# A change to a kernel

A Trainium2 kernel in Tile. Each change is traced through the code before it is run; then its result is given, and at the end why.

## The inputs

From the reference program:

~~~python
D_MODEL = 1024
BATCH = 1
SEQ = 512
DEPTH = 2
GRID_W = 64
CTX_LEN = 256
N_BRANCH = 3
N_MOD = 6
ATTN_HEADS = D_MODEL // 256
ATTN_HD = 64
ATTN_VD = 2 * ATTN_HD
ATTN_W = ATTN_HEADS * ATTN_VD
QBLOCK = 128
ROPE_BASE = 10000.0
ROPE_AXIS_DIM = ATTN_HD // 2
ROPE_FREQS = ROPE_AXIS_DIM // 2
LAMBDA_INIT_BASE = 0.8
LAMBDA_INIT_AMP = 0.6
LAMBDA_INIT_RATE = 0.3
POOL_WINDOWS = (2, 4, 8, 16)
POOL_GROUPS = len(POOL_WINDOWS)
POOL_W = D_MODEL // 2
POOL_GC = POOL_W // POOL_GROUPS
HYENA_W = D_MODEL // 2
HYENA_ORDER = 2
HYENA_SHORT = 3
HYENA_BANDS = 16
HYENA_EMB = 2 * HYENA_BANDS + 1
HYENA_FFN = 64
HYENA_FAST_DECAY = 0.3
HYENA_SLOW_DECAY = 1.5
HYENA_TARGET = 1e-2
FFN_HIDDEN = -(-(8 * D_MODEL) // (3 * 256)) * 256
Q0 = 0
K0 = Q0 + ATTN_W
V0 = K0 + ATTN_W
P0 = V0 + ATTN_W
H0 = P0 + POOL_W
G0 = H0 + (HYENA_ORDER + 1) * HYENA_W
IN_W = G0 + N_BRANCH * D_MODEL
EPS = 1e-6
kernel_name = 'hybrid_diffattn_pool_hyena_dit'
~~~

The reference program's inputs, by name, type and shape:

~~~text
x: float32 [1, 512, 1024]
c: float32 [1, 1024]
ctx: float32 [1, 256, 1024]
c_ctx: float32 [1024]
w_mod: float32 [2, 1024, 6144]
b_mod: float32 [2, 6144]
norm1_g: float32 [2, 1024]
norm2_g: float32 [2, 1024]
w_in: float32 [2, 1024, 6656]
lam_qk: float32 [2, 4, 64]
subln_g: float32 [2, 128]
w_attn_o: float32 [2, 512, 1024]
w_pool: float32 [2, 4, 128, 128]
pool_scale: float32 [2, 512]
w_pool_o: float32 [2, 512, 1024]
w_short: float32 [2, 3, 1536]
b_short: float32 [2, 1536]
hf_w1: float32 [2, 33, 64]
hf_b1: float32 [2, 64]
hf_freq1: float32 [2, 64]
hf_w2: float32 [2, 64, 64]
hf_b2: float32 [2, 64]
hf_freq2: float32 [2, 64]
hf_w3: float32 [2, 64, 2048]
hy_bias: float32 [2, 2, 512]
w_hy_o: float32 [2, 512, 1024]
w_out: float32 [2, 1024, 1024]
w_ffn_in: float32 [2, 1024, 5632]
w_ffn_out: float32 [2, 2816, 1024]
final_g: float32 [1024]
~~~

## The kernel

This version passes the check below. Parts that the changes do not touch are left out, as marked.

~~~python
import math
from contextlib import ExitStack
import numpy as np
import concourse.bass as bass
import concourse.tile as tile
from concourse import mybir
from concourse._compat import with_exitstack
F32 = mybir.dt.float32
F32R = mybir.dt.float32r
AF = mybir.ActivationFunctionType
ALU = mybir.AluOpType
AX = mybir.AxisListType
P = 128
D = 1024
L = 512
C = 256
T = L + C
KD = 8
FH = 22
HEADS = 4
EPS = 1e-6
WIN = (2, 4, 8, 16)
PADC = 8
MAGIC = 12582912.0
INV2PI = 0.15915494309189535
PI_LO = 3.1415925
C1 = 6.28125
C2 = 0.0019340515136718750
C3 = 1.2556660135463881e-06
R_N1, R_N2, R_BM, R_SUB, R_PS, R_WS, R_BS, R_HF = 0, 8, 16, 64, 65, 69, 105, 117
NCOL = 121
FFN_PARTS = ((6,6,5,5), (8, 7, 7))
GF = (((2, 2, 2), (0, 0, 0), (2, 2, 1), (0, 0, 0), (2, 2, 1), (0, 0, 0), (2, 2, 1), (0, 0, 0)),
      ((2, 2, 1), (2, 2, 1), (2, 2, 1), (5, 2, 0)))
GF0 = (3, 2)
def constants():
# ... lines 37 to 41 left out
    ang = s[:, None] * w[None, :]
    c["dft"] = np.stack([np.cos(ang), -np.sin(ang)], 1).astype(f)
    ang = w[:, None] * (s[None, :] + 128)
    c["idft"] = np.stack([np.cos(ang) / 128.0, -np.sin(ang) / 128.0], 1).astype(f)
    sg = np.where(s % 2 == 0, 1.0, -1.0)
    c["sgn"] = np.stack([sg, -sg], 1).astype(f)
    inv = (f(1.0) / (f(10000.0) ** (np.arange(16, dtype=f) * f(2.0) / f(32.0)))).astype(f)
    tok = np.arange(L)
    pos = np.stack([(tok // 64).astype(f), (tok % 64).astype(f)], 0)
    rope = np.zeros((P, 2, L), f)
    for p in range(P):
# ... lines 53 to 64 left out
    for n, base in ((L, 0), (C, L)):
        t01 = np.linspace(0.0, 1.0, n, dtype=np.float64).astype(f)
        tr = np.arange(n, dtype=f)
        an = (f(2.0 * math.pi) * tr)[:, None] * bands[None, :] / f(n)
        zz = np.concatenate([t01[:, None], np.cos(an), np.sin(an)], -1).astype(f)
        ex = np.exp(-t01[:, None] * deltas[None, :]).astype(f)
        nb = n // P
        z[:, 0, base:base + n] = zz.T
        for b in range(nb):
            t = 128 * (b + 1) - np.arange(P)
            z[:, 1, base + 128 * b:base + 128 * (b + 1)] = zz[np.minimum(t, n - 1)].T
        for m in range(-nb, nb):
            if m >= 0:
                v = ex[128 * m:128 * (m + 1)]
            else:
                t = 128 * (-m) - np.arange(P)
                v = np.where((t < n)[:, None], ex[np.minimum(t, n - 1)], 0.0)
            i = m + nb
            dec[q0 + i // 2, :, i % 2, :] = v
        q0 += nb
    c["zt"] = z
    c["dec"] = np.ascontiguousarray(dec.reshape(6, P, 2, 4, P).transpose(0, 3, 1, 2, 4))
    edge = np.ones((4, 2, 8), f)
    for g, wd in enumerate(WIN):
        hf = wd // 2
        for i in range(hf):
            edge[g, 0, i] = wd / (i + hf)
            edge[g, 1, i] = wd / (2 * hf - i) if i else 1.0
    c["edge"] = np.broadcast_to(edge.reshape(1, 64), (P, 64)).copy()
    return c
def layouts(inp):
    d = {}
    x = np.concatenate([inp["x"][0], inp["ctx"][0]], 0)
    d["ht"] = np.ascontiguousarray(x.T).reshape(KD, P, T)
    d["cc"] = np.ascontiguousarray(np.stack([inp["c"][0], inp["c_ctx"]], -1).reshape(KD, P, 2).transpose(1, 0, 2))
    cols = np.empty((2, P, NCOL), np.float32)
    for l in range(2):
        for r, n in ((R_N1, "norm1_g"), (R_N2, "norm2_g"), (R_BM, "b_mod"), (R_SUB, "subln_g"),
                     (R_PS, "pool_scale"), (R_WS, "w_short"), (R_BS, "b_short")):
            v = inp[n][l].reshape(-1, P)
            cols[l, :, r:r + v.shape[0]] = v.T
        for i, n in enumerate(("hf_b1", "hf_freq1", "hf_b2", "hf_freq2")):
            cols[l, 0:64, R_HF + i] = inp[n][l]
            cols[l, 64:128, R_HF + i] = inp[n][l]
    d["cols"] = cols
    def tiles(w, n):
        k, m = w.shape[1] // P, w.shape[2] // n
        return np.ascontiguousarray(w.reshape(-1, k, P, m, n).transpose(0, 3, 2, 1, 4)).reshape(-1, m, P, k * n)
    d["w_mod_first"] = tiles(inp["w_mod"][0:1, :, 0:2 * D], P)
    d["w_in"] = tiles(inp["w_in"], P)
    d["w_out"] = tiles(inp["w_out"], P)
    d["w_ffn_in"] = tiles(inp["w_ffn_in"], P)
    d["w_ffn_out"] = tiles(inp["w_ffn_out"], P)
    for n in ("w_attn_o", "w_pool_o", "w_hy_o"):
        d[n] = tiles(inp[n], 2 * P)
    for n in ("x", "ctx", "w_mod", "lam_qk", "w_pool", "hf_w1", "hf_w2", "hf_w3", "hy_bias", "final_g"):
        d[n] = np.ascontiguousarray(inp[n])
    return d
@with_exitstack
def build(ctx: ExitStack, tc: tile.TileContext, io: dict, out: bass.AP, dbg=None):
    nc = tc.nc
    V, A, PE, SP, G = nc.vector, nc.scalar, nc.tensor, nc.sync, nc.gpsimd
    cst = ctx.enter_context(tc.tile_pool(name="cst", bufs=1))
    sm = ctx.enter_context(tc.tile_pool(name="sm", bufs=4))
    wp = ctx.enter_context(tc.tile_pool(name="wp", bufs=2))
    keep = ctx.enter_context(tc.tile_pool(name="keep", bufs=1))
    dr = ctx.enter_context(tc.tile_pool(name="dr", bufs=1, space=bass.MemoryType.DRAM))
    uid = [0]
    def nm(s):
        uid[0] += 1
        return f"{s}{uid[0]}"
    ph, tg = {}, {}
    def half(side, name, **tags):
        shut(side)
        st = ExitStack()
        pool = st.enter_context(tc.tile_pool(name=f"{name}_{side}", bufs=1, reuse_waits="tile", side=side))
        ph[side] = (st, tags)
        for t, (size, cnt) in tags.items():
            assert t not in tg, t
            tg[t] = (pool, size, cnt)
            pool.tile([P, size // 4], F32, tag=t, name=nm("first"), bufs=cnt)
    def shut(side):
        if side in ph:
            st, tags = ph.pop(side)
            for t in tags:
                del tg[t]
            st.close()
    def PT(tag, n, shape, dt=F32):
        pool, size, cnt = tg[tag]
        assert int(np.prod(shape[1:])) * 4 <= size, (tag, n, shape)
        return pool.tile(shape, dt, tag=tag, name=nm(n), bufs=cnt)
    def TA(n, dt=F32R, shape=None):
        return keep.tile(shape or [P, T], dt, tag="a", name=nm(n), bufs=16)
    def TH(n, dt=F32):
        return keep.tile([P, T], dt, tag="h", name=nm(n), bufs=8)
    def TP(n, dt=F32, shape=None):
        return PT("p", n, shape or [P, min(tg["p"][1] // 4, T)], dt)
    def TB(n, dt=F32, shape=None):
        return PT("b", n, shape or [P, 512], dt)
    def FB(tag, n, dt=F32, shape=None):
        return PT(tag if tag in tg else "b", n, shape or [P, 512], dt)
    def SM(n, w, bufs=4):
        return sm.tile([P, w], F32, tag=f"sm{w}x{bufs}", name=nm(n), bufs=bufs)
    def CT(n, shape, dt=F32):
        return cst.tile(shape, dt, tag=n, name=n)
    ps = {}
    def open_psum(layer):
        st = ExitStack()
        ps["pool"] = st.enter_context(tc.tile_pool(name=f"ps{layer}", bufs=4, space=bass.MemoryType.PSUM, reuse_waits="tile"))
        ps["layer"] = layer
        return st
    def PX(n="x"):
        return ps["pool"].tile([P, 512], F32, tag="x", name=nm(n), bufs=4)
    LAT, CTX = (0, L), (L, C)
    HALF = ((0, 256), (256, 256))
    class Acc:
        def __init__(self, rng):
            self.rng = rng
            if ps["layer"] == 0:
                t = ps["pool"].tile([P, 1024], F32, tag="d", name=nm("d"), bufs=2)
                self.aps = [t[:, c:c + n] for c, n in rng]
                end = rng[-1][0] + rng[-1][1]
                self.whole = [(t[:, rng[0][0]:end], rng[0][0], end - rng[0][0])]
            else:
                t = ps["pool"].tile([P, 512], F32, tag="d", name=nm("d"), bufs=4)
                self.aps = [t[:, c:c + n] if c < L else PX("dx")[:, 0:n] for c, n in rng]
                self.whole = [(a, c, n) for a, (c, n) in zip(self.aps, rng)]
        def segs(self):
            return [(a, c, n) for a, (c, n) in zip(self.aps, self.rng)]
        def pieces(self):
            return self.whole
    def split_to(hi, lo, src):
        A.copy(hi, src)
        V.tensor_tensor(out=lo, in0=src, in1=hi.bitcast(F32), op=ALU.subtract)
    ahead = [0]
    def units(src, K, mts, xs, rng, evict):
        per = 2 if K <= 4 else 1
        def step(m):
            n = K * per * P
            raw = wp.tile([P, 1024], F32, tag="wr", name=nm("wr"), bufs=3)
            SP.dma_start(out=raw[:, 0:n], in_=src(m))
            wh = wp.tile([P, 1024], F32R, tag="wh", name=nm("wh"), bufs=2)
            wl = wp.tile([P, 1024], F32R, tag="wl", name=nm("wl"), bufs=2)
            with tc.high_priority(offset=ahead[0]):
                split_to(wh[:, 0:n], wl[:, 0:n], raw[:, 0:n])
            x = xs() if callable(xs) else xs
            for j in range(per):
                acc = Acc(rng)
                for k in range(K):
                    for pi, (w, xi) in enumerate(((wh, 0), (wh, 1), (wl, 0))):
                        c0 = (k * per + j) * P
                        for o, c, nn in acc.segs():
                            PE.matmul(o, w[:, c0:c0 + P], x[k][xi][:, c:c + nn],
                                      start=(k == 0 and pi == 0), stop=(k == K - 1 and pi == 2))
                evict(m + j, acc)
        return [lambda m=m: step(m) for m in mts]
    def rstd(src, n, inv_n, name):
        t = SM(name + "t", n)
        V.tensor_scalar(out=t[:], in0=src, scalar1=inv_n, scalar2=EPS, op0=ALU.mult, op1=ALU.add)
        s = SM(name + "s", n)
        A.activation(s[:], t[:], AF.Sqrt)
        r = SM(name + "r", n)
        V.reciprocal(r[:], s[:])
        q = SM(name + "q", n)
        V.tensor_tensor(out=q[:], in0=r[:], in1=r[:], op=ALU.mult)
        V.tensor_tensor(out=q[:], in0=q[:], in1=t[:], op=ALU.mult)
        V.tensor_scalar(out=q[:], in0=q[:], scalar1=-0.5, scalar2=1.5, op0=ALU.mult, op1=ALU.add)
        r2 = SM(name + "z", n)
        V.tensor_tensor(out=r2[:], in0=r[:], in1=q[:], op=ALU.mult)
        return r2
    def spread(r, j0, n):
        dg = TB("dg")
        for j in range(n):
            V.tensor_scalar(out=dg[:, j * P:(j + 1) * P], in0=ident[:], scalar1=r[:, j0 + j:j0 + j + 1],
                            scalar2=None, op0=ALU.mult)
        o = PX("sp")
        PE.matmul(o[:, 0:n * P], ones[:], dg[:, 0:n * P], start=True, stop=True)
        return o[:, 0:n * P]
    def sumsq_add(st, hk, c0, n):
        cs = slice(c0, c0 + n)
        if c0 not in st:
            st[c0] = keep.tile([P, L], F32, tag="ssq", name=nm("ssq"), bufs=2)
            A.activation(st[c0][:, 0:n], hk[:, cs], AF.Square)
        else:
            sq = TB("sq")
            A.activation(sq[:, 0:n], hk[:, cs], AF.Square)
            V.tensor_tensor(out=st[c0][:, 0:n], in0=st[c0][:, 0:n], in1=sq[:, 0:n], op=ALU.add)
    def stats(src, n):
        o = PX("st")
        for j in range(n):
            PE.matmul(o[:, j:j + 1], src[:, j * P:(j + 1) * P], ones[:, 0:1], start=True, stop=True)
        return o[:, 0:n]
    def norm_steps(hs, st, rng, g, sh, a):
# ... lines 258 to 260 left out
        b = spread(r, 0, n // P)
        cs = slice(c0, c0 + n)
        for k in range(KD):
            yield
            if len(a) <= k:
                a.append((TA("ah"), TA("al")))
            hi, lo = a[k]
            t = TB("nt")
# ... lines 269 to 271 left out
            V.scalar_tensor_tensor(out=lo[:, cs], in0=t[:, 0:n], scalar=sh[s][:, k:k + 1],
                                   in1=hi[:, cs].bitcast(F32), op0=ALU.add, op1=ALU.subtract)
    norms = []
    def norm_more(n=1):
        while n and norms:
            try:
                next(norms[0])
                n -= 1
            except StopIteration:
                norms.pop(0)
    cols = [CT(f"cols{l}", [P, NCOL]) for l in range(2)]
    mods = [CT(f"mod{l}", [P, 48, 2]) for l in range(2)]
    cact = CT("cact", [P, 8, 2])
    def first_norm(hs, more):
        o = PX("mo")
        ov = o[:, 0:16].rearrange("p (m v) -> p m v", v=2)
        acc = [[TB("ma") for _ in range(2)] for _ in range(2)]
        big = PT("kl", "xt", [P, 3, 1024])
        xt = [big[:, i] for i in range(3)] + [PT("u", "xt", [P, 1024])[:] for _ in range(2)]
        xt.append(PT("kc", "xt", [P, 1024])[:])
        ss = SM("ss", 24, bufs=1)
        sr = SM("sr", 6)
        for i in range(8):
            if i == 0:
# ... lines 296 to 299 left out
            for h in range(2):
                SP.dma_start(out=hv[h][:], in_=io["w_mod_first"][0, 8 + i, :, h * 512:(h + 1) * 512])
            src = io["w_mod"][0][i * P:(i + 1) * P, 0:1024]
            if i < 7:
                t = PT("y", "wm", [P, 1024]) if i < 4 else wp.tile([P, 1024], F32, tag="wr", name=nm("wr"), bufs=3)
# ... lines 305 to 313 left out
            for v in range(2):
                for h in range(2):
# ... lines 316 to 318 left out
                    else:
                        V.scalar_tensor_tensor(out=acc[v][h][:], in0=rows[h], scalar=cact[:, i, v:v + 1],
                                               in1=acc[v][h][:], op0=ALU.mult, op1=ALU.add)
            if i == 0:
                for j in range(6):
                    sq = ps["pool"].tile([P, 1024], F32, tag="d", name=nm("d"), bufs=2)
                    for q in range(4):
                        qs = slice(q * 256, q * 256 + 256)
                        A.activation(sq[:, qs], xt[j][:, qs], AF.Square, accum_out=ss[:, j * 4 + q:j * 4 + q + 1])
            if i == 0:
                V.tensor_reduce(out=sr[:], in_=ss[:].rearrange("p (j q) -> p j q", q=4), axis=AX.X, op=ALU.add)
                r = rstd(sr[:], 6, 1.0 / D, "n")
                for j in range(6):
# ... lines 332 to 339 left out
        for v in range(2):
            for m in range(8):
                PE.matmul(o[:, 16 + v * 8 + m:17 + v * 8 + m], acc[v][m // 4][:, (m % 4) * P:(m % 4 + 1) * P],
                          ones[:, 0:1], start=True, stop=True)
        for v in range(2):
            V.tensor_tensor(out=mods[0][:, 8:16, v], in0=ov[:, :, v], in1=cols[0][:, R_BM + 8:R_BM + 16],
                            op=ALU.add)
            V.tensor_tensor(out=mods[0][:, 0:8, v], in0=o[:, 16 + v * 8:24 + v * 8],
                            in1=cols[0][:, R_BM:R_BM + 8], op=ALU.add)
        g, sh = norm_cols(0, 0, 2)
        a = []
        for k in range(8):
            hi, lo = TA("ah"), TA("al")
            for s, (c0, n) in enumerate((LAT, CTX)):
                cs = slice(c0, c0 + n)
                A.activation(hi[:, cs], hs[k][:, cs], AF.Identity, scale=g[s][:, k:k + 1], bias=sh[s][:, k:k + 1])
                V.tensor_scalar(out=hs[k][:, cs], in0=hs[k][:, cs], scalar1=g[s][:, k:k + 1],
                                scalar2=sh[s][:, k:k + 1], op0=ALU.mult, op1=ALU.add)
                V.tensor_tensor(out=lo[:, cs], in0=hs[k][:, cs], in1=hi[:, cs].bitcast(F32), op=ALU.subtract)
            a.append((hi, lo))
        return a
    def mod_steps(l, n, nv):
        for hf in range(2):
            acc = [(FB("fl", "ma") if "aw" not in tg else TH("ma")) for _ in range(nv)]
            for k in range(8):
                raw = FB("fx", "mr")
                SP.dma_start(out=raw[:], in_=io["w_mod"][l][k * P:(k + 1) * P,
                                                           n * 1024 + hf * 512:n * 1024 + (hf + 1) * 512])
                for v in range(nv):
                    sc = cact[:, k, v:v + 1]
                    ac = acc[v][:, 0:512]
                    if k == 0:
                        V.tensor_scalar(out=ac, in0=raw[:], scalar1=sc, scalar2=None, op0=ALU.mult)
                    else:
                        V.scalar_tensor_tensor(out=ac, in0=raw[:], scalar=sc, in1=ac, op0=ALU.mult, op1=ALU.add)
                if k < 7:
                    yield False, nv
            o = PX("mo")
            for v in range(nv):
                for m in range(4):
                    PE.matmul(o[:, v * 4 + m:v * 4 + m + 1], acc[v][:, m * P:(m + 1) * P], ones[:, 0:1],
                              start=True, stop=True)
            m0 = n * 8 + hf * 4
            for v in range(nv):
                V.tensor_tensor(out=mods[l][:, m0:m0 + 4, v], in0=o[:, v * 4:v * 4 + 4],
                                in1=cols[l][:, R_BM + m0:R_BM + m0 + 4], op=ALU.add)
            yield True, nv
    background = []
    whole = [True]
    def step():
        while background:
            try:
                whole[0], cost = next(background[0])
                return cost
            except StopIteration:
                background.pop(0)
        return None
    def pump(n=1):
        while n > 0:
            c = step()
            if c is None:
                return
            n -= c
    def settle():
        while not whole[0]:
            step()
    def finish(n=0):
        while len(background) > n and step() is not None:
            pass
    def norm_cols(l, which, nv):
        sc = 1 if which == 0 else 4
        r = R_N1 if which == 0 else R_N2
        g, sh = [], []
        for v in range(nv):
            t = CT(nm(f"g{l}{which}{v}"), [P, 8])
            V.scalar_tensor_tensor(out=t[:], in0=mods[l][:, sc * 8:sc * 8 + 8, v], scalar=1.0,
                                   in1=cols[l][:, r:r + 8], op0=ALU.add, op1=ALU.mult)
            s = CT(nm(f"s{l}{which}{v}"), [P, 8])
            V.tensor_copy(s[:], mods[l][:, (sc - 1) * 8:sc * 8, v])
            g.append(t)
            sh.append(s)
        return g, sh
    psum = open_psum(0)
    half("left", "hyena0", mh=(3072, 2), w=(4096, 1), fm=(3072, 4), kl=(14336, 1))
    half("right", "hyena0", kc=(6144, 1), u=(6144, 2), y=(4096, 4), b=(2048, 10))
    SP.dma_start(out=cact[:], in_=io["cc"])
    SP.dma_start(out=cols[0][:], in_=io["cols"][0])
    ident = CT("ident", [P, P])
    SP.dma_start(out=ident[:], in_=io["ident"])
    ones = CT("ones", [P, P])
    V.memset(ones[:], 1.0)
    A.activation(cact[:], cact[:], AF.Silu)
    dfth, dftl, idfth, idftl = (CT(n, [P, 2, P], F32R) for n in ("dfth", "dftl", "idfth", "idftl"))
    idft = CT("idft", [P, 2, P])
    sgn = CT("sgn", [P, 2])
    def transforms():
        dft = TB("dftraw")
        SP.dma_start(out=dft[:, 0:256], in_=io["dft"].rearrange("p r f -> p (r f)"))
        SP.dma_start(out=idft[:], in_=io["idft"])
        SP.dma_start(out=sgn[:], in_=io["sgn"])
        split_to(dfth[:].rearrange("p r f -> p (r f)"), dftl[:].rearrange("p r f -> p (r f)"), dft[:, 0:256])
        split_to(idfth[:], idftl[:], idft[:])
    def sin_of(dst, src, b, f):
        w = src.shape[1]
        x, t = FB("fx", "sx")[:, 0:w], FB("fx", "sn")[:, 0:w]
        V.tensor_scalar(out=x, in0=src, scalar1=b, scalar2=f, op0=ALU.add, op1=ALU.mult)
        V.tensor_scalar(out=t, in0=x, scalar1=INV2PI, scalar2=MAGIC, op0=ALU.mult, op1=ALU.add)
        V.tensor_scalar(out=t, in0=t, scalar1=-MAGIC, scalar2=None, op0=ALU.add)
        for cc in (C1, C2, C3):
            V.scalar_tensor_tensor(out=x, in0=t, scalar=-cc, in1=x, op0=ALU.mult, op1=ALU.add)
        V.tensor_scalar(out=x, in0=x, scalar1=PI_LO, scalar2=-PI_LO, op0=ALU.min, op1=ALU.max)
        A.activation(dst, x, AF.Sin)
    def mlp_steps(l, res):
        W = T if l == 0 else L
        rng = [LAT, CTX] if l == 0 else [LAT]
        z = [FB("fx", "z", F32, [P, W]) if l else PT("fm", "z", [P, W]) for _ in range(2)]
        for d in range(2):
            SP.dma_start(out=z[d][0:33, 0:W], in_=io["zt"][:, d, 0:W])
        w12 = FB("fx", "w12", shape=[P, 2, 64])
        SP.dma_start(out=w12[0:33, 0, :], in_=io["hf_w1"][l])
        SP.dma_start(out=w12[0:64, 1, :], in_=io["hf_w2"][l])
        SP.dma_start(out=w12[64:128, 1, :], in_=io["hf_w2"][l])
        w3 = PT("w", "w3", [P, 2, 512])
        cl = cols[l]
        yield False, 0
        h = z
        for i in range(2):
            acc = [(PX("ml")[:, 0:n], c0, n) for c0, n in rng]
            for d in range(2):
                rs = slice(64 * d, 64 * d + 64)
                ks = rs if i else slice(0, 33)
                for o, c0, nn in acc:
                    PE.matmul(o[rs, :], w12[ks, i, :], h[d][ks, c0:c0 + nn], start=True, stop=True)
            hn = FB("fx", "fh", F32, [P, W]) if l else PT("fm", "fh", [P, W])
            for o, c0, nn in acc:
                sin_of(hn[:, c0:c0 + nn], o, cl[:, R_HF + 2 * i:R_HF + 1 + 2 * i],
                       cl[:, R_HF + 1 + 2 * i:R_HF + 2 + 2 * i])
            h = [hn, hn]
            if i == 0:
                for d in range(2):
                    SP.dma_start(out=w3[64 * d:64 * d + 64].rearrange("p o c -> p (o c)"),
                                 in_=io["hf_w3"][l][:, d * 1024:(d + 1) * 1024])
            yield False, 5
        hh, hl = PT("mh", "fhh", [P, W], F32R), PT("mh", "fhl", [P, W], F32R)
        res.append((hh, hl, w3))
        split_to(hh[:, 0:W], hl[:, 0:W], h[0][:, 0:W])
        yield False, 1
    def w3_cols(mlp, cg):
        w = FB("fl", "w3s", F32R, [P, 2, 2, P])
        src = mlp[2][:, :, cg * P:(cg + 1) * P]
        A.copy(w[:, 0], src)
        V.tensor_tensor(out=w[:, 1], in0=src, in1=w[:, 0].bitcast(F32), op=ALU.subtract)
        return w
    def filter_steps(l, mlp, cg, lat, rinv, seg_out):
        hh, hl, _ = mlp
# ... lines 495 to 497 left out
        q0 = 0 if lat else 4
        cc = slice(cg * P, cg * P + P)
        acc = FB("fl", "fa", shape=[P, 2, 2, P])
        af = acc[:].rearrange("p b o c -> p (b o c)")
        pairs = [-4, -2, 2, 0] if lat else [-2, 0]
        G = {}
        def seg(dl, cur, cb, pr, pb):
            K, done = seg_out(dl + nb - 1)
            for r in range(2):
                V.scalar_tensor_tensor(
                    out=K[:, :, r, :],
                    in0=cur[1 - r][:, cb * 256:cb * 256 + 256].rearrange("p (o c) -> p o c", o=2),
                    scalar=sgn[:, r:r + 1],
                    in1=pr[r][:, pb * 256:pb * 256 + 256].rearrange("p (o c) -> p o c", o=2),
                    op0=ALU.mult, op1=ALU.add)
            done()
        brow = FB("fl", "brow", shape=[1, 2, 256])
        SP.dma_start(out=brow[:, 0, :].rearrange("q (o c) -> q o c", o=2), in_=io["hy_bias"][l:l + 1, :, cc])
        for n, p in enumerate(pairs):
            o = PX("fg")
            for b in range(2):
                m = p + b
                if m >= 0:
                    rows, c0 = slice(0, 64), base + 128 * m
                else:
                    rows, c0 = slice(64, 128), base + 128 * (-m - 1)
                ov = o[:, b * 256:b * 256 + 256]
                PE.matmul(ov, hh[rows, c0:c0 + P], w3[rows, 0], start=True, stop=False)
                PE.matmul(ov, hh[rows, c0:c0 + P], w3[rows, 1], start=False, stop=False)
                PE.matmul(ov, hl[rows, c0:c0 + P], w3[rows, 0], start=False, stop=True)
            dc = FB("fx", "dec", shape=[P, 2, P])
            SP.dma_start(out=dc[:], in_=io["dec"][q0 + (p + nb) // 2, cg])
            g = FB("fx", "g", shape=[P, 2, 2, P])
            V.tensor_tensor(out=g[:], in0=o[:].rearrange("p (b o c) -> p b o c", b=2, o=2),
                            in1=dc[:].rearrange("p b (o c) -> p b o c", o=1).to_broadcast([P, 2, 2, P]),
# ... lines 533 to 536 left out
            else:
                ga = FB("fx", "ga")
                A.activation(ga[:], gf, AF.Abs)
                V.tensor_tensor(out=af, in0=af, in1=ga[:], op=ALU.add)
            gh, gl = FB("fx", "gh", F32R), FB("fx", "gl", F32R)
            split_to(gh[:], gl[:], gf)
            yield False, 2
            if p == 0:
                o = PX("fn")
# ... lines 546 to 555 left out
            for o, r in ((re, 0), (im, 1)):
                PE.matmul(o[:], dfth[:, r, :], gh[:], start=True, stop=False)
                PE.matmul(o[:], dfth[:, r, :], gl[:], start=False, stop=False)
                if r == 0 and p == 0:
                    PE.matmul(o[:, 0:256], ones[0:1, :], brow[:, 1, :], start=False, stop=False)
                PE.matmul(o[:], dftl[:, r, :], gh[:], start=False, stop=True)
            sre, sim = FB("fg", "sre"), FB("fg", "sim")
            A.copy(sre[:], re[:])
            A.copy(sim[:], im[:])
            G[p] = (sre, sim)
            if p > -nb and p <= 0:
                seg(p, (re, im), 0, G[p - 2], 1)
            seg(p + 1, (re, im), 1, G[p], 0)
            if lat and p == 0:
                seg(2, G[2], 0, G[0], 1)
            yield False, 2
    def spectra(l, mlp, cg, lat):
        rinv = SM("rinv", 2, bufs=8)
        K = PT("kl" if lat else "kc", "K", [P, 7 if lat else 3, 2, 2, P])
        for _ in filter_steps(l, mlp, cg, lat, rinv[:], lambda i: (K[:, i], lambda: None)):
            pass
        return K, rinv
    rinv1 = CT("rinv1", [P, 4, 2])
    ksp = dr.tile([4, P, 7, 512], F32, name="ksp")
    def spectra_steps():
        res = []
        yield from mlp_steps(1, res)
        def place(cg, i):
            t = FB("fx", "K", F32, [P, 2, 2, P])
            return t, lambda: SP.dma_start(out=ksp[cg, :, i, :], in_=t[:].rearrange("p o r c -> p (o r c)"))
        for cg in range(4):
            yield from filter_steps(1, res[0], cg, True, rinv1[:, cg, :], lambda i, cg=cg: place(cg, i))
        yield True, 0
    def forward(vh, vl, nb):
        u = PT("u", "U", [P, 3, nb, P])
        w = nb * P
        for r in range(2):
            o = PX("ur")
            PE.matmul(o[:, 0:w], dfth[:, r, :], vh[:, 0:w], start=True, stop=False)
            PE.matmul(o[:, 0:w], dfth[:, r, :], vl[:, 0:w], start=False, stop=False)
            PE.matmul(o[:, 0:w], dftl[:, r, :], vh[:, 0:w], start=False, stop=True)
            A.copy(u[:, 1 + r].rearrange("p b c -> p (b c)"), o[:, 0:w])
            if r == 1:
                A.activation(u[:, 0].rearrange("p b c -> p (b c)"), o[:, 0:w], AF.Copy, scale=-1.0)
        return u
    def spectral(K, oo, U, nb):
        y = PT("y", "Y", [P, nb, 2, P])
        for j in range(nb):
            i0 = nb - 1 - j
            for r in range(2):
                us = U[:, 1 - r:3 - r, j, :]
                ub = us.rearrange("p (o r) c -> p o r c", o=1).to_broadcast([P, nb, 2, P])
                kb = K[:, i0:i0 + nb, oo, r:r + 1, :].to_broadcast([P, nb, 2, P])
                if j == 0 and r == 0:
                    V.tensor_tensor(out=y[:], in0=ub, in1=kb, op=ALU.mult)
                else:
# ... lines 612 to 616 left out
        def __init__(self, l, mlp, cg, lat):
            self.l, self.mlp, self.cg, self.lat = l, mlp, cg, lat
            self.nb = 4 if lat else 2
            self.w = self.nb * P
            self.base = 0 if lat else L
            self.ready = False
        def filt(self):
            if not self.ready:
                if self.l:
                    self.K, self.rinv = PT(("kl", "km")[self.cg % 2], "K", [P, 7, 2, 2, P]), rinv1[:, self.cg, :]
                    SP.dma_start(out=self.K[:].rearrange("p i o r c -> p (i o r c)"),
                                 in_=ksp[self.cg].rearrange("p i f -> p (i f)"))
                else:
                    self.K, self.rinv = spectra(self.l, self.mlp[0], self.cg, self.lat)
                self.ready = True
# ... lines 632 to 646 left out
        def first(self):
            self.y = spectral(self.K, 0, self.U, self.nb)
# ... lines 649 to 663 left out
        def second(self):
            self.y = spectral(self.K, 1, self.U, self.nb)
        def last(self):
            nb, w, y = self.nb, self.w, self.y
            ds = slice(self.base, self.base + w)
            o = PX("yo")
            for i in range(nb):
                for r in range(2):
                    PE.matmul(o[:, i * P:(i + 1) * P], y[:, i, r, :], idft[:, r, :], start=(r == 0), stop=(r == 1))
            V.scalar_tensor_tensor(out=self.x2[:, ds], in0=o[:, 0:w], scalar=self.rinv[:, 1:2],
                                   in1=self.x2[:, ds], op0=ALU.mult, op1=ALU.mult)
    def hyena_in(l, a, cg):
        cl = cols[l]
        rng = [LAT, CTX] if l == 0 else [LAT]
        W = T if l == 0 else L
        res = []
        def short(mt, acc):
            j = mt - 16
            y = PT("fm", "fm", [P, W]) if j < 8 else TH("x2") if l == 0 else PT("x2", "x2", [P, W])
            for o, c0, nn in acc.pieces():
                A.activation(y[:, c0:c0 + nn], o, AF.Identity, scale=cl[:, R_WS + 12 + j:R_WS + 13 + j],
                             bias=cl[:, R_BS + j:R_BS + j + 1])
            for tap, (a0, b0) in ((0, (1, 0)), (24, (0, 1))):
                for o, c0, nn in acc.segs():
                    V.scalar_tensor_tensor(out=y[:, c0 + a0:c0 + nn - b0], in0=o[:, b0:nn - a0],
                                           scalar=cl[:, R_WS + tap + j:R_WS + tap + j + 1],
                                           in1=y[:, c0 + a0:c0 + nn - b0], op0=ALU.mult, op1=ALU.add)
            res.append(y)
# ... lines 692 to 695 left out
    def layer(l, a, hs, first, prepare):
        last = l == 1
        cx = not last
        W = T if cx else L
# ... lines 700 to 706 left out
        if l:
            hsp = dr.tile([KD, P, T], F32, name=f"hsp{l}")
# ... lines 709 to 712 left out
        ysp = dr.tile([4, P, T], F32, name=f"ysp{l}")
        gsp = dr.tile([24, P, T], F32, name=f"gsp{l}")
        def gate(mt, acc):
            g = PT("pp", "gt", [P, W]) if "pp" in tg else TH("gt")
            for o, c0, nn in acc.pieces():
                A.activation(g[:, c0:c0 + nn], o, AF.Sigmoid)
            SP.dma_start(out=gsp[mt - 28, :, 0:W], in_=g[:, 0:W])
        gates = units(win, 8, range(28, 52), a, rng, gate)
        def fill(n):
            for _ in range(n):
                if gates:
                    gates.pop(0)()
                    norm_more(2)
# ... lines 726 to 755 left out
        qkv = [{} for _ in range(HEADS)]
        def roped(mt, acc):
            segs = acc.segs()
            o = segs[0][0]
# ... lines 760 to 775 left out
        posts = []
        def vtok(mt, acc):
            hi, lo = (PT(("kva", "kvb")[mt % 2], "vt", [P, T], F32R) for _ in range(2))
            vfs = []
# ... lines 780 to 784 left out
            def post():
                for vf, c0, n in vfs:
                    o = PX("vtp")
                    for j in range(n // P):
                        PE.transpose(o[:, j * P:(j + 1) * P], vf[:, j * P:(j + 1) * P], ident[:])
                    split_to(hi[:, c0:c0 + n], lo[:, c0:c0 + n], o[:, 0:n])
            posts.append(post)
        def qkv_units(h):
            return (units(win, 8, [8 + h], a, [LAT, CTX], vtok) + units(win, 8, [4 + h], a, [LAT, CTX], roped)
                    + units(win, 8, [h], a, rng, roped))
# ... lines 795 to 849 left out
        def values(h, ats, q0, ot):
            kts = list(range(6)) if q0 < L else [4, 5]
            vh, vl = qkv[h]["v"]
            o = PX("av")
            n = 0
            for kt, (ah, al, c) in zip(kts, ats):
                ks = slice(kt * P, (kt + 1) * P)
                for x, y in ((vh, ah), (vh, al), (vl, ah)):
                    PE.matmul(o[:, 0:256], x[:, ks], y[:, c:c + 256], start=(n == 0), stop=(n == 3 * len(kts) - 1))
                    n += 1
            A.copy(ot[:, q0:q0 + 256], o[:, 0:256])
        def sub_stats(ot):
            sqs = []
            for c0, n in rng:
                sq = keep.tile([P, L], F32, tag="ssq", name=nm("osq"), bufs=2)
                A.activation(sq[:, 0:n], ot[:, c0:c0 + n], AF.Square)
                sqs.append((sq, c0, n))
            return sqs
        def sub_rstd(sqs):
            o = PX("st")
            for sq, c0, n in sqs:
                for j in range(n // P):
                    PE.matmul(o[:, c0 // P + j:c0 // P + j + 1], sq[:, j * P:(j + 1) * P], ones[:, 0:1],
                              start=True, stop=True)
            return rstd(o[:, 0:W // P], W // P, 1.0 / P, "o")
        def sub_norm(ot, r):
            for c0, n in rng:
                b = spread(r, c0 // P, n // P)
                cs = slice(c0, c0 + n)
                V.scalar_tensor_tensor(out=ot[:, cs], in0=ot[:, cs], scalar=subg[:, l:l + 1], in1=b,
                                       op0=ALU.mult, op1=ALU.mult)
        LP = PADC + L + PADC
        PB = LP + C + PADC
        mixed = []
        def pool(mt, acc):
            g = mt - 12
            u, n1, n2 = (PT("pp", "pu", [P, PB if cx else LP]) for _ in range(3))
            for c0, n in ((0, PADC), (PADC + L, PADC)) + (((LP + C, PADC),) if cx else ()):
# ... lines 888 to 893 left out
            while s < WIN[g]:
# ... lines 895 to 898 left out
                V.tensor_tensor(out=nx[:, lo:hi], in0=cur[:, lo - h0:hi - h0], in1=cur[:, lo + h1:hi + h1],
                                op=ALU.add)
                cur = nx
                s *= 2
# ... lines 903 to 916 left out
            mx = TH("mx")
            mixed.append(mx)
            def post():
                ac = Acc(rng)
                for o, c0, nn in ac.segs():
                    for pi, (x, y) in enumerate(((wh, p_h), (wh, p_l), (wl, p_h))):
                        PE.matmul(o, x[:], y[:, c0:c0 + nn], start=(pi == 0), stop=(pi == 2))
                for o, c0, nn in ac.pieces():
                    A.activation(mx[:, c0:c0 + nn], o, AF.Copy, scale=cl[:, R_PS + g:R_PS + g + 1])
            posts.append(post)
        qz = [[PT("qz", "qz", [P, W], F32R) for _ in range(2)] for _ in range(2)]
        for m in range(2):
# ... lines 929 to 933 left out
        def fill():
            old = posts[:]
            posts.clear()
            if dense:
                dense.pop(0)()
            for p in old:
                p()
            pump(4)
        def rest():
            if left:
                left.pop(0)()
        for _ in range(3):
# ... lines 946 to 948 left out
        for _ in range(GF[l][-1][1]):
            gates.pop(0)()
        u.last()
        SP.dma_start(out=ysp[u.cg, :, 0:W], in_=u.x2[:, 0:W])
        half("right", f"att{l}", kvb=(4 * T, 4), pw=(512, 3), b=(2048, 3 if cx else 6), aw=(4 * T, 3 if cx else 4),
             pp=(4 * (W + 24), 5), at=(2048, 6), **(dict(fx=(2048, 2)) if cx else {}))
        if cx:
            background.append(mod_steps(0, 2, 2))
            background.append(mod_steps(0, 3, 2))
        for h in range(HEADS):
            dense += units(win, 8, [12 + h], a, rng, pool)
            dense += qkv_units(h + 1) if h + 1 < HEADS else gates
            ot = TH("ot")
            oraw.append(ot)
            m = {}
            aws = [weights(h, i * P, True) for i in range(2)]
            rest()
            fill()
            rest()
            m["a"] = turn(aws[0:2], True)
            aws += [weights(h, i * P, True) for i in range(2, 4)]
            fill()
            rest()
            values(h, m["a"], 0, ot)
            awc = [weights(h, L + i * P, False) for i in range(2)] if cx else None
            fill()
            m["b"] = turn(aws[2:4], True)
            rest()
            fill()
            values(h, m["b"], 256, ot)
            def tail_turn(m=m, awc=awc):
                if awc:
                    m["c"] = turn(awc, False)
            def tail_values(h=h, m=m, ot=ot):
                if "c" in m:
                    values(h, m["c"], L, ot)
                m["sq"] = sub_stats(ot)
            def tail_rstd(m=m):
                m["r"] = sub_rstd(m["sq"])
# ... lines 988 to 993 left out
        def split_all(ts):
            res = []
            for t in ts:
                hi, lo = (PT("xs", "xs", [P, W], F32R) if "xs" in tg else TA("xs") for _ in range(2))
                split_to(hi[:, 0:W], lo[:, 0:W], t[:, 0:W])
                res.append((hi, lo))
            return res
        mg = {}
        if cx:
            background.append(mod_steps(0, 4, 2))
        def gated(i, acc):
            g = PT("mg" if 8 <= i < 16 else "gl" if "gm" not in tg or i % 3 else "gm", "g", [P, W])
            SP.dma_start(out=g[:, 0:W], in_=gsp[i, :, 0:W])
            for o, c0, nn in acc.pieces():
                V.tensor_tensor(out=g[:, c0:c0 + nn], in0=o, in1=g[:, c0:c0 + nn], op=ALU.mult)
            return g
        def ev_p(d, acc):
            mg[d] = gated(8 + d, acc)
        def ev_a(d, acc):
            g = gated(d, acc)
            V.tensor_tensor(out=mg[d][:, 0:W], in0=mg[d][:, 0:W], in1=g[:, 0:W], op=ALU.add)
        ms = {}
        def ev_y(d, acc):
            g = gated(16 + d, acc)
            V.tensor_tensor(out=g[:, 0:W], in0=mg[d][:, 0:W], in1=g[:, 0:W], op=ALU.add)
            hi, lo = TA("gh"), TA("gl2")
            split_to(hi[:, 0:W], lo[:, 0:W], g[:, 0:W])
            ms[d] = (hi, lo)
        def branch(name, ts, ev, more):
            xs = split_all(ts)
            for u in units(lambda m: io[name][l, m // 2], 4, range(0, 8, 2), xs, rng, ev):
                u()
                more()
# ... lines 1027 to 1029 left out
        half("right", f"mrg{l}", b=(2048, 6), gm=(4 * W, 8))
        branch("w_attn_o", oraw, ev_a, lambda: pump(2))
        settle()
        half("right", f"mry{l}", b=(2048, 6), gm=(4 * W, 6), xs=(4 * W, 8))
        yl = []
        for j in range(4):
            t = TH("yl")
            SP.dma_start(out=t[:, 0:W], in_=ysp[j, :, 0:W])
            yl.append(t)
        branch("w_hy_o", yl, ev_y, lambda: pump(2))
        settle()
        shut("left")
        shut("right")
        if cx:
            half("left", "ffn0", mh=(2048, 2), w=(4096, 1), fl=(2048, 3), fg=(2048, 6), fx=(2048, 7))
            half("right", "ffn0", b=(2048, 4), p=(4 * T, 15))
        else:
            half("right", "ffn1", b=(2048, 12), p=(2048, 32))
        h2 = {}
        st2 = {}
        def ev_out(d, acc):
            for o, c0, nn in acc.segs():
                if d not in h2:
                    h2[d] = TH("h")
                    SP.dma_start(out=h2[d][:, 0:W], in_=hsp[d, :, 0:W])
                cs = slice(c0, c0 + nn)
                s = 0 if c0 < L else 1
                V.scalar_tensor_tensor(out=h2[d][:, cs], in0=o, scalar=mods[l][:, 16 + d, s:s + 1],
                                       in1=h2[d][:, cs], op0=ALU.mult, op1=ALU.add)
                sumsq_add(st2, h2[d], c0, nn)
        a = []
        nxt = []
        for r in cuts:
            for u in units(lambda m: io["w_out"][l, m], 8, range(8), [ms[d] for d in range(8)], [r], ev_out):
                u()
                pump(4)
                norm_more()
            norm_more(99)
            if not a:
                finish()
                g2, s2 = norm_cols(l, 1, 1 if last else 2)
            norms.append(norm_steps([h2[d] for d in range(8)], st2, r, g2, s2, a))
            norm_more()
        hs = [h2[d] for d in range(8)]
        if cx:
            background.append(mod_steps(0, 5, 2))
            for n in range(6):
                background.append(mod_steps(1, n, 2 if n < 2 else 1))
            background.append(spectra_steps())
        f0 = 0
        st3 = {}
        sg, hid = {}, {}
        def ev_gate(f, acc):
            if f not in sg:
                sg[f] = TP("si")
            for o, c0, nn in acc.pieces():
                A.activation(sg[f][:, c0:c0 + nn], o, AF.Silu)
        def ev_up(mt, acc):
            f = mt - FH
            if f not in hid:
                hid[f] = (TP("hh", F32R), TP("hl", F32R))
            hi, lo = hid[f]
            for o, c0, nn in acc.pieces():
                cs = slice(c0, c0 + nn)
                V.tensor_tensor(out=sg[f][:, cs], in0=o, in1=sg[f][:, cs], op=ALU.mult)
                split_to(hi[:, cs], lo[:, cs], sg[f][:, cs])
        def ffn_in(f, r, n=3):
            wsrc = lambda m: io["w_ffn_in"][l, m]
            for u in units(wsrc, 8, [f], a, r, ev_gate) + units(wsrc, 8, [FH + f], a, r, ev_up):
                u()
                pump(n)
                norm_more(2)
        for pi, n in enumerate(FFN_PARTS[l]):
            final = pi == len(FFN_PARTS[l]) - 1
            fs = list(range(f0, f0 + n))
            if pi == 0:
                for r in cuts:
                    for f in fs[:2]:
                        ffn_in(f, [r], 0)
                    norm_more(99)
                fs = fs[2:]
            for f in fs:
                ffn_in(f, rng)
            def ev_h(d, acc):
                for o, c0, nn in acc.segs():
                    cs = slice(c0, c0 + nn)
                    s = 0 if c0 < L else 1
                    V.scalar_tensor_tensor(out=hs[d][:, cs], in0=o, scalar=mods[l][:, 40 + d, s:s + 1],
                                           in1=hs[d][:, cs], op0=ALU.mult, op1=ALU.add)
                    if final:
                        sumsq_add(st3, hs[d], c0, nn)
            for r in ([[c] for c in cuts] if final else [rng]):
                for u in units(lambda m: io["w_ffn_out"][l, m][:, f0 * P:(f0 + n) * P], n, range(8),
# ... lines 1123 to 1125 left out
                    norm_more(1)
                if final and last:
                    finish_out(hs, st3, r[0])
                elif final and r[0] == LAT:
                    finish()
                    half("left", "hyena1", fm=(2048, 4), kl=(14336, 1), bs=(2048, 3))
                    g1, s1 = norm_cols(1, 0, 2)
                    norms.append(norm_steps(hs, st3, LAT, g1, s1, nxt))
                    norm_more()
                    K0 = PT("kl", "K", [P, 7, 2, 2, P])
# ... lines 1136 to 1142 left out
        first = hyena_in(1, nxt, 0)
        norms.append(norm_steps(hs, st3, CTX, g1, s1, nxt))
        return hs, nxt, (first, K0)
    gb = []
    def finish_out(hs, st, r):
        c0, n = r
        if not gb:
            for i in range(2):
                gb.append(TB("gb"))
                SP.dma_start(out=gb[i][:], in_=io["final_g"][i * 512:(i + 1) * 512].partition_broadcast(P))
        rr = rstd(stats(st[c0], n // P), n // P, 1.0 / D, "f")
        for j in range(n // P):
            for hf in range(2):
                o = PX("fo")
                for k in range(4):
                    PE.transpose(o[:, k * P:(k + 1) * P], hs[hf * 4 + k][:, c0 + j * P:c0 + (j + 1) * P], ident[:])
                t = TB("fo")
                V.scalar_tensor_tensor(out=t[:], in0=o[:], scalar=rr[:, j:j + 1],
                                       in1=gb[hf][:], op0=ALU.mult, op1=ALU.mult)
                SP.dma_start(out=out[0, c0 + j * P:c0 + (j + 1) * P, hf * 512:(hf + 1) * 512], in_=t[:])
    res = []
    mlp0 = mlp_steps(0, res)
    next(mlp0)
    hs = [TH("h") for _ in range(KD)]
    a0 = first_norm(hs, mlp0)
    transforms()
    def first_filters(mlp):
        for _ in mlp0:
            pass
        mlp.extend(res)
    edge = CT("edge", [P, 4, 2, 8])
    SP.dma_start(out=edge[:], in_=io["edge"].rearrange("p (g s i) -> p g s i", g=4, s=2))
    SP.dma_start(out=cols[1][:], in_=io["cols"][1])
    lrow = TB("lrow", shape=[1, 2, 4, 64])
    SP.dma_start(out=lrow[:], in_=io["lam_qk"].rearrange("(o l) q d -> o l q d", o=1))
    lam_p = TB("lamp", shape=[1, 4, 64])
    lr = lrow[:].rearrange("o l (a b) d -> o (l a) b d", b=2)
    V.tensor_tensor(out=lam_p[:], in0=lr[:, :, 0, :], in1=lr[:, :, 1, :], op=ALU.mult)
    lam_s = CT("lams", [1, 8])
    V.tensor_reduce(out=lam_s[:, 0:4], in_=lam_p[:], axis=AX.X, op=ALU.add)
    A.activation(lam_s[:, 4:8], lam_s[:, 0:4], AF.Exp)
    lam_init = [0.8 - 0.6 * math.exp(-0.3 * l) for l in range(2)]
    lam_d = CT("lamd", [1, 2])
    for l in range(2):
        V.tensor_tensor(out=lam_d[:, l:l + 1], in0=lam_s[:, 4 + 2 * l:5 + 2 * l],
                        in1=lam_s[:, 5 + 2 * l:6 + 2 * l], op=ALU.subtract)
        V.tensor_scalar(out=lam_d[:, l:l + 1], in0=lam_d[:, l:l + 1], scalar1=lam_init[l], scalar2=-1.0,
                        op0=ALU.add, op1=ALU.mult)
    o = PX("lm")
    PE.matmul(o[:, 0:2], ones[0:1, :], lam_d[:], start=True, stop=True)
    nlam = CT("nlam", [P, 2])
    V.tensor_copy(nlam[:], o[:, 0:2])
    subg = CT("subg", [P, 2])
    for l in range(2):
        V.tensor_scalar(out=subg[:, l:l + 1], in0=cols[l][:, R_SUB:R_SUB + 1],
                        scalar1=1.0 - lam_init[l], scalar2=None, op0=ALU.mult)
    hs, a1, vx1 = layer(0, a0, hs, None, first_filters)
# ... lines 1200 to 1204 left out
_OUT = (1, L, D)
def kernel(**inputs):
    import concourse.bacc as bacc
    from concourse.bass_utils import run_bass_kernel_spmd
    nc = bacc.Bacc("TRN2", target_bir_lowering=False, num_devices=1)
    arrays, io = {}, {}
    data = layouts({n: np.asarray(a) for n, a in inputs.items()})
    data.update(constants())
    for n, a in data.items():
        arrays[f"in_{n}_dram"] = a
        io[n] = nc.dram_tensor(f"in_{n}_dram", a.shape, mybir.dt.from_np(a.dtype), kind="ExternalInput").ap()
    out = nc.dram_tensor("out_0_dram", _OUT, F32, kind="ExternalOutput").ap()
# ... lines 1217 to 1221 left out
~~~

## The check

Each version is built for the chip and then run in the instruction-level simulator with its race detector on. The run must end, and the outputs must be finite and agree with the reference within bounds. A version can fail by a data race, a semaphore race, a deadlock, NaN or inf, wrong values, a read of memory that it has not written, or a refusal by the build. The simulator fills memory that was never written with NaN and refuses most reads of bytes that still belong to an earlier tile. Tile gives a tile its slot at its first write; tiles of one tag take their slots in the order in which the code first writes them, while other ready work may be reordered; a deadlock over slots is found when the kernel is built.

## Change 1, to the kernel above

~~~diff
--- before.py
+++ after.py
@@ -110,6 +110,9 @@
     def tiles(w, n):
         k, m = w.shape[1] // P, w.shape[2] // n
         return np.ascontiguousarray(w.reshape(-1, k, P, m, n).transpose(0, 3, 2, 1, 4)).reshape(-1, m, P, k * n)
+    d["c_row"] = np.ascontiguousarray(np.stack([inp["c"][0], inp["c_ctx"]], 0))
+    w = np.concatenate([inp["w_mod"][0, :, 5 * D:], inp["w_mod"][1]], 1)
+    d["w_mod_rows"] = np.ascontiguousarray(w.T).reshape(7, KD, P, D)
     d["w_mod_first"] = tiles(inp["w_mod"][0:1, :, 0:2 * D], P)
     d["w_in"] = tiles(inp["w_in"], P)
     d["w_out"] = tiles(inp["w_out"], P)
@@ -384,6 +387,34 @@
                 V.tensor_tensor(out=mods[l][:, m0:m0 + 4, v], in0=o[:, v * 4:v * 4 + 4],
                                 in1=cols[l][:, R_BM + m0:R_BM + m0 + 4], op=ALU.add)
             yield True, nv
+    def mod_row_steps(todo):
+        cb = [[FB("fg", "cb") for _ in range(2)] for _ in range(2)]
+        for v in range(2):
+            for hf in range(2):
+                SP.dma_start(out=cb[v][hf][:],
+                             in_=io["c_row"][v, hf * 512:(hf + 1) * 512].partition_broadcast(P))
+                A.activation(cb[v][hf][:], cb[v][hf][:], AF.Silu)
+        yield False, 0
+        for l, n, i, nv in todo:
+            pr = SM("pr", 32, bufs=2)
+            pv = pr[:].rearrange("p (v h m) -> p v h m", v=2, h=2)
+            for m in range(8):
+                for hf in range(2):
+                    raw = FB("fx", "mr")
+                    SP.dma_start(out=raw[:], in_=io["w_mod_rows"][i, m][:, hf * 512:(hf + 1) * 512])
+                    for v in range(nv):
+                        t = FB("fl", "mt")
+                        V.scalar_tensor_tensor(out=t[:], in0=raw[:], scalar=1.0, in1=cb[v][hf][:], op0=ALU.mult,
+                                               op1=ALU.mult, accum_out=pv[:, v, hf, m:m + 1])
+                    if m % 4 == 3 and hf:
+                        ms = slice(m - 3, m + 1)
+                        mo = slice(n * 8 + m - 3, n * 8 + m + 1)
+                        bm = cols[l][:, R_BM + n * 8 + m - 3:R_BM + n * 8 + m + 1]
+                        for v in range(nv):
+                            V.tensor_tensor(out=pv[:, v, 0, ms], in0=pv[:, v, 0, ms], in1=pv[:, v, 1, ms], op=ALU.add)
+                            V.tensor_tensor(out=mods[l][:, mo, v], in0=pv[:, v, 0, ms], in1=bm, op=ALU.add)
+                    yield False, nv
+        yield True, 0
     background = []
     whole = [True]
     def step():
@@ -1072,9 +1103,7 @@
             norm_more()
         hs = [h2[d] for d in range(8)]
         if cx:
-            background.append(mod_steps(0, 5, 2))
-            for n in range(6):
-                background.append(mod_steps(1, n, 2 if n < 2 else 1))
+            background.append(mod_row_steps([(0, 5, 0, 2)] + [(1, n, 1 + n, 2 if n < 2 else 1) for n in range(6)]))
             background.append(spectra_steps())
         f0 = 0
         st3 = {}
~~~

### Trace

1. The diff, hunk by hunk.
 - `layouts`: two new DRAM inputs. `c_row` is [2, 1024]. `w_mod_rows` is [7, 8, 128, 1024], built from the transposed `w_mod` columns.
 - `mod_row_steps`: four `cb` tiles on tag "fg", `mr` tiles on "fx", `mt` tiles on "fl", and a new tag "sm32x2" (`pr`, 128 bytes, two slots). VectorE dot products use `accum_out`, and `mods[l]` is written. No PSUM is touched.
 - `layer`: seven `mod_steps` generators become one `mod_row_steps` in front of `spectra_steps`.

2. Layout arithmetic. `inp["w_mod"][0, :, 5 * D:]` is [1024, 1024] and `w_mod[1]` is [1024, 6144], so the concatenation is [1024, 7168]. Its transpose reshapes to [i, m, p, k], with flat column i*1024 + m*128 + p. Slot i=0 is layer 0, n=5. Slot 1+n is layer 1, module n. The todo list gives `(0, 5, 0, 2)` and `(1, n, 1 + n, ...)`, which matches. `c_row` row 0 is `c[0]` and row 1 is `c_ctx`, the order in which `cc` stacks them. `data.update` and the loop `for n, a in data.items()` declare both new names as inputs. Inside `layouts` the new `w` does not disturb `tiles`, which has `w` as its own parameter.

3. First trip by shapes. `io["c_row"][v, hf*512:(hf+1)*512]` is one-dimensional with 512 elements. It is broadcast over 128 partitions into a [P, 512] tile, the form that `final_g` takes. Silu is then applied in place on the whole tile. `raw` is `io["w_mod_rows"][0, 0][:, 0:512]`, [128, 512]: partition p holds 512 inputs of output column p. The instruction forms (raw * 1.0) * cb and sums it along the row into `pv[:, v, hf, m:m+1]`, a [P, 1] column. A row sum is the reduction VectorE can do, along the free dimension. All operands are fp32 in SBUF and start at partition 0, so the Trainium skill's VectorE rule about two SBUF inputs in different quadrants is met.

4. Does `accum_out` mean a plain sum here? The Trainium skill's account of VectorE calls an accumulator-output instruction a main one plus an accumulator read, and does not say how the fold is chosen for this instruction. The printed code takes `accum_out` only on an ACTIVATE. The dot-product reading is the natural one, and nothing printed contradicts it; this stays a residual doubt.

5. Middle trip, m=3, hf=1. The condition `m % 4 == 3 and hf` holds. `ms` is 0..3. For every v below nv, the columns of both halves for m=0..3 were written by the eight preceding trips. The first add puts half 0 plus half 1 into half 0, exactly in place. The second adds `cols[l]` columns R_BM+n*8+0..3 into `mods[l][:, n*8:n*8+4, v]`. Last trip, m=7, hf=1: `ms` is 4..7 and `mo` is n*8+4..n*8+7. With nv=1, half of `pr` (v=1) is never written, yet no line reads it. The accumulator reads and the adds share VectorE, where a pipeline flush alone would not make a dependent read safe; Tile derives the waits from the accesses to `pr`, the accumulator output being one of its written operands.

6. Is `mods[0][:, 40:48]` written in program order before `ev_h` reads it? `finish()` under `if not a` has emptied the background before the append. Part 0 of layer 0 has n=6; its first two f use `pump(0)`, which does nothing. The other four call `ffn_in(f, rng)` with `pump(3)` after each of two units: eight pumps. The first pump takes the cost-0 setup step, then a step of cost 2 (3 to 1), then another (1 to -1): trips 1 and 2. Each later pump takes two trips. That is 2 + 7*2 = 16 trips, and layer 0's module has 8*2 = 16. Trip 16 writes `mods` columns 44..47 before its yield. Up to where `w_ffn_out` begins the count is exact, with no margin, and the setup step's cost of 0 is what makes it sixteen. `w_ffn_out` comes afterwards, so the reads follow the writes.

7. Layer 1's modules. `norm_cols(1, 0, 2)` runs after `finish()` in the final part, which drains the whole generator and `spectra_steps`. The nv values are unchanged: 2 for n=0 and 1, otherwise 1. `cols[1]` is loaded before `layer(0, ...)` is called. `whole[0]` stays False for longer now, but `settle()` is called only in the branch phases, and layer 0's background is drained before layer 1's.

8. Can "fg" jam? It has six slots in `ffn0`. The four `cb` tiles live at most until the last module, and `background[0]` is exhausted before `spectra_steps` starts, so no `sre` or `sim` is first written in between. Afterwards all four `cb` slots are releasable, their readers all being earlier instructions. "fl" has three slots; each `mt` is written once and never read, so its release depends only on that one VectorE instruction. "fx" has seven; each `raw` is freed after at most two reads. `pr` has two slots for modules used in sequence. No tile waits on one written after it, so no cycle arises.

9. Space, since `ffn0` looks tight. `keep` is 49152 + 24576 + 4096 = 77824. `wp` is 7*4096 = 28672. Left `ffn0` is 4096 + 4096 + 6144 + 12288 + 14336 = 40960. Right is 8192 + 15*3072 = 54272. That makes 201728. The printed `cst` tiles come to about 8.9 KB with 32-byte padding, and the printed `sm` tags to about 0.7 KB. The new tag adds 256 bytes, giving roughly 211.6 thousand of the about 212,800 bytes (about 208 KiB) usable by the Trainium skill's SBUF page. About 1.2 KB remains for tags on left-out lines; the exact total cannot be formed, but 256 bytes fits what is visible.

10. The removed code. The old `mod_steps` calls took a PSUM "x" tile and matmuls at the end of each half; those go, and no later wait depends on them, since `mods` is a tile tracked by its accesses. The function itself remains in use for layer 0, n=2..4. Summing 1024 fp32 products in two halves differs from the matmul order only by rounding.

11. Weighing. No certain fault was found. The riskiest new access is `ev_h` reading `mods[0][:, 40 + d, s:s + 1]`, closed by `yield False, 0` together with the 16 trips of eight `pump(3)` calls. Behind it stand the meaning of `accum_out` and the small remaining space. The forecast is that the version passes.

Verdict before the run: it passes the check (chance of passing: 84 in 100).

### Result

The version passed the check.

## Why change 1 passed

A near version read memory that it had not written, or went out of bounds:

~~~text
RuntimeError: Attempt to read data for sbuf tensor mod0_71 (id: 8) accessed memory that's uninitialized
~~~

From that version to this one:

~~~diff
--- before.py
+++ after.py
@@ -407,10 +407,12 @@
                         V.scalar_tensor_tensor(out=t[:], in0=raw[:], scalar=1.0, in1=cb[v][hf][:], op0=ALU.mult,
                                                op1=ALU.mult, accum_out=pv[:, v, hf, m:m + 1])
+                    if m % 4 == 3 and hf:
+                        ms = slice(m - 3, m + 1)
+                        mo = slice(n * 8 + m - 3, n * 8 + m + 1)
+                        bm = cols[l][:, R_BM + n * 8 + m - 3:R_BM + n * 8 + m + 1]
+                        for v in range(nv):
+                            V.tensor_tensor(out=pv[:, v, 0, ms], in0=pv[:, v, 0, ms], in1=pv[:, v, 1, ms], op=ALU.add)
+                            V.tensor_tensor(out=mods[l][:, mo, v], in0=pv[:, v, 0, ms], in1=bm, op=ALU.add)
                     yield False, nv
-            for v in range(nv):
-                ms = slice(n * 8, n * 8 + 8)
-                V.tensor_tensor(out=pv[:, v, 0, :], in0=pv[:, v, 0, :], in1=pv[:, v, 1, :], op=ALU.add)
-                V.tensor_tensor(out=mods[l][:, ms, v], in0=pv[:, v, 0, :],
-                                in1=cols[l][:, R_BM + n * 8:R_BM + n * 8 + 8], op=ALU.add)
         yield True, 0
     background = []
~~~

The weakest place is the first read of layer 0's module 5. `ev_h` takes `mods[l][:, 40 + d, s:s + 1]`, and nothing drains the generator before part 0's `w_ffn_out` units begin.

Part 0 has 6 tiles. The first two use `ffn_in(f, [r], 0)`, which pumps nothing; the other four run `pump(3)` after two units each, so eight pumps. The setup step costs 0 and each trip costs 2, so a pump takes two trips: 16, exactly the module's 8*2.

The generator then stops at its 16th `yield False, nv`. In this version `if m % 4 == 3 and hf:` sits ahead of that yield, so columns 40..43 are traced at trip 8 and 44..47 at trip 16.

In the near version the only write of these columns stood after the loop, behind that yield, and needed one more resume. `ev_h` was therefore traced first and read bytes never written. The message names `mod0_71`, matching `mods[0]`; that the reader is `ev_h` is likely, since the message does not name it.

The deciding rule is from the code: a generator's instructions exist only up to the yield it has reached, and Tile cannot order a read after a write that is traced later.

On a chip. No chip run of this version is shown, and a pass in the simulator leaves that open.

The trace in hindsight. Step 6 decided it: both versions make the same 16 trips, and a write that stands ahead of the yield, as in "Trip 16 writes `mods` columns 44..47 before its yield", is what separates them. Its "no margin" does not hold for columns 40..43, which `ev_h` reads first: they are already written at trip 8.

One false detail, in step 5: "written by the eight preceding trips". At m=3, hf=1 only seven trips precede; the eighth set of columns is written in the current trip, just above the adds.

Step 9's total recounts to about 211.6 thousand bytes, but rests on left-out lines for other tags; the build settles that it fits. Step 4's reading of `accum_out` as a plain row sum was a guess; the agreeing values settle it for the simulator.

To carry over. When work in a background generator is resumed by a cost budget, count the resumes that occur before the first consumer is traced, and check that the producing write stands before the last yield reached, not after it.
